# GpSimd constant setup and its ordering before the later masking of the spatial-gating weights

A Trainium2 kernel in raw Bass, reviewed for correctness before it was run.

## The reference

~~~python
import math
import jax, jax.numpy as jnp
from jax import lax
import numpy as np
D_MODEL = 2048
BATCH = 1
SEQ = 256
DEPTH = 2
CHUNK = 64
N_MIXERS = 2
N_ATTN_LAYERS = (DEPTH + 1) // 2
N_SGU_LAYERS = DEPTH // 2
HEAD_DIM = 64
N_HEADS = D_MODEL // HEAD_DIM
N_KV_HEADS = 4
GROUP = N_HEADS // N_KV_HEADS
Q_WIDTH = N_HEADS * HEAD_DIM
KV_WIDTH = N_KV_HEADS * HEAD_DIM
QKV_WIDTH = Q_WIDTH + 2 * KV_WIDTH
WINDOW = 128
WINDOW_CHUNKS = WINDOW // CHUNK
BAND = WINDOW_CHUNKS * CHUNK
ROT_DIM = HEAD_DIM // 4
ROPE_THETA = 500000.0
NEG_INF = -1e30
SGU_BLOCK = 128
SGU_WIDTH = D_MODEL
SGU_GROUPS = 8
SGU_GROUP_DIM = SGU_WIDTH // SGU_GROUPS
D_FF = 4 * D_MODEL
NORM_EPS = 1e-6
POS_OFFSET_MAX = 65536
kernel_name = "hybrid_swa_sink_gmlp_trunk"
def rms_norm(x, g):
    xf = x.astype(jnp.float32)
    y = xf * lax.rsqrt(jnp.mean(xf * xf, axis=-1, keepdims=True) + NORM_EPS)
    return (y * g.astype(jnp.float32)).astype(x.dtype)
def partial_rotary(t, cos, sin):
    half = ROT_DIM // 2
    tr = t[..., :ROT_DIM].astype(jnp.float32)
    t1, t2 = tr[..., :half], tr[..., half:]
    rot = jnp.concatenate([t1 * cos - t2 * sin, t2 * cos + t1 * sin], axis=-1)
    return jnp.concatenate([rot.astype(t.dtype), t[..., ROT_DIM:]], axis=-1)
def chunk_band(t):
    parts = []
    for s in range(WINDOW_CHUNKS - 1, -1, -1):
        if s == 0:
            parts.append(t)
        else:
            pad = [(0, 0), (s, 0)] + [(0, 0)] * (t.ndim - 2)
            parts.append(jnp.pad(t[:, :-s], pad))
    return jnp.concatenate(parts, axis=2)
def sliding_window_sink_attention(h, positions, w_qkv, w_o, sinks):
    B, S, _ = h.shape
    n_chunks = S // CHUNK
    qkv = h @ w_qkv
    q = qkv[..., :Q_WIDTH].reshape(B, S, N_HEADS, HEAD_DIM)
    k = qkv[..., Q_WIDTH:Q_WIDTH + KV_WIDTH].reshape(B, S, N_KV_HEADS, HEAD_DIM)
    v = qkv[..., Q_WIDTH + KV_WIDTH:].reshape(B, S, N_KV_HEADS, HEAD_DIM)
    inv_freq = ROPE_THETA ** (-jnp.arange(0, ROT_DIM, 2, dtype=jnp.float32) / ROT_DIM)
    ang = positions.astype(jnp.float32)[..., None] * inv_freq
    cos = jnp.cos(ang)[:, :, None, :]
    sin = jnp.sin(ang)[:, :, None, :]
    q = partial_rotary(q, cos, sin)
    k = partial_rotary(k, cos, sin)
    q = q.reshape(B, n_chunks, CHUNK, N_KV_HEADS, GROUP, HEAD_DIM).astype(jnp.float32)
    kb = chunk_band(k.reshape(B, n_chunks, CHUNK, N_KV_HEADS, HEAD_DIM)).astype(jnp.float32)
    vb = chunk_band(v.reshape(B, n_chunks, CHUNK, N_KV_HEADS, HEAD_DIM)).astype(jnp.float32)
    shift_j = (WINDOW_CHUNKS - 1) - jnp.arange(BAND) // CHUNK
    valid = jnp.arange(n_chunks)[:, None] >= shift_j[None, :]
    scale = 1.0 / math.sqrt(HEAD_DIM)
    scores = jnp.einsum('bcqkgd,bcjkd->bckgqj', q, kb) * scale
    scores = jnp.where(valid[None, :, None, None, None, :], scores, NEG_INF)
    sink = sinks.astype(jnp.float32).reshape(1, 1, N_KV_HEADS, GROUP, 1, 1)
    m = jnp.maximum(jnp.max(scores, axis=-1, keepdims=True), sink)
    p = jnp.exp(scores - m)
    probs = p / (jnp.sum(p, axis=-1, keepdims=True) + jnp.exp(sink - m))
    o = jnp.einsum('bckgqj,bcjkd->bcqkgd', probs, vb)
    o = o.reshape(B, S, Q_WIDTH).astype(h.dtype)
    return o @ w_o
def chunked_spatial_gating(h, w_in, ln_g, ln_b, w_s, b_s):
    B, S, _ = h.shape
    z = jax.nn.gelu(h @ w_in)
    u, v = z[..., :SGU_WIDTH], z[..., SGU_WIDTH:]
    vf = v.astype(jnp.float32)
    mu = jnp.mean(vf, axis=-1, keepdims=True)
    var = jnp.mean(jnp.square(vf - mu), axis=-1, keepdims=True)
    vn = (vf - mu) * lax.rsqrt(var + NORM_EPS) * ln_g.astype(jnp.float32) + ln_b.astype(jnp.float32)
    vn = vn.reshape(B, S // SGU_BLOCK, SGU_BLOCK, SGU_GROUPS, SGU_GROUP_DIM)
    cidx = jnp.arange(SGU_BLOCK) // CHUNK
    mask = cidx[None, :] <= cidx[:, None]
    ws = jnp.where(mask[None], w_s.astype(jnp.float32), 0.0)
    sv = jnp.einsum('gij,bnjgc->bnigc', ws, vn) + b_s.astype(jnp.float32).T[:, :, None]
    gated = u.astype(jnp.float32) * sv.reshape(B, S, SGU_WIDTH)
    return gated.astype(h.dtype) @ w_out_placeholder_guard(w_s, gated) if False else None
def w_out_placeholder_guard(a, b):
    return a
def sgu_mixer(h, w_in, ln_g, ln_b, w_s, b_s, w_out):
    B, S, _ = h.shape
    z = jax.nn.gelu(h @ w_in)
    u, v = z[..., :SGU_WIDTH], z[..., SGU_WIDTH:]
    vf = v.astype(jnp.float32)
    mu = jnp.mean(vf, axis=-1, keepdims=True)
    var = jnp.mean(jnp.square(vf - mu), axis=-1, keepdims=True)
    vn = (vf - mu) * lax.rsqrt(var + NORM_EPS) * ln_g.astype(jnp.float32) + ln_b.astype(jnp.float32)
    vn = vn.reshape(B, S // SGU_BLOCK, SGU_BLOCK, SGU_GROUPS, SGU_GROUP_DIM)
    cidx = jnp.arange(SGU_BLOCK) // CHUNK
    mask = cidx[None, :] <= cidx[:, None]
    ws = jnp.where(mask[None], w_s.astype(jnp.float32), 0.0)
    sv = jnp.einsum('gij,bnjgc->bnigc', ws, vn) + b_s.astype(jnp.float32).T[:, :, None]
    gated = u.astype(jnp.float32) * sv.reshape(B, S, SGU_WIDTH)
    return gated.astype(h.dtype) @ w_out
def squared_relu_mlp(h, w_up, w_down):
    return jnp.square(jax.nn.relu(h @ w_up)) @ w_down
def setup_inputs(seed: int = 0) -> dict:
    key = jax.random.key(seed)
    ks = jax.random.split(key, 16)
    f32 = jnp.float32
    x = jax.random.normal(ks[0], (BATCH, SEQ, D_MODEL), f32)
    offsets = jax.random.randint(ks[1], (BATCH, 1), 0, POS_OFFSET_MAX, dtype=jnp.int32)
    positions = offsets + jnp.arange(SEQ, dtype=jnp.int32)[None, :]
    norm_gains = 1.0 + 0.05 * jax.random.normal(ks[2], (DEPTH, 4, D_MODEL), f32)
    attn_w_qkv = jax.random.normal(ks[3], (N_ATTN_LAYERS, D_MODEL, QKV_WIDTH), f32) * D_MODEL ** -0.5
    attn_w_o = jax.random.normal(ks[4], (N_ATTN_LAYERS, Q_WIDTH, D_MODEL), f32) * Q_WIDTH ** -0.5
    attn_sinks = jax.random.normal(ks[5], (N_ATTN_LAYERS, N_HEADS), f32)
    sgu_w_in = jax.random.normal(ks[6], (N_SGU_LAYERS, D_MODEL, 2 * SGU_WIDTH), f32) * D_MODEL ** -0.5
    sgu_ln_g = 1.0 + 0.05 * jax.random.normal(ks[7], (N_SGU_LAYERS, SGU_WIDTH), f32)
    sgu_ln_b = 0.02 * jax.random.normal(ks[8], (N_SGU_LAYERS, SGU_WIDTH), f32)
    sgu_w_s = jax.random.normal(ks[9], (N_SGU_LAYERS, SGU_GROUPS, SGU_BLOCK, SGU_BLOCK), f32) * SGU_BLOCK ** -0.5
    sgu_b_s = 0.1 * jax.random.normal(ks[10], (N_SGU_LAYERS, SGU_GROUPS, SGU_BLOCK), f32)
    sgu_w_out = jax.random.normal(ks[11], (N_SGU_LAYERS, SGU_WIDTH, D_MODEL), f32) * SGU_WIDTH ** -0.5
    mlp_w_up = jax.random.normal(ks[12], (DEPTH, D_MODEL, D_FF), f32) * D_MODEL ** -0.5
    mlp_w_down = jax.random.normal(ks[13], (DEPTH, D_FF, D_MODEL), f32) * D_FF ** -0.5
    return {"x": x, "positions": positions, "norm_gains": norm_gains,
            "attn_w_qkv": attn_w_qkv, "attn_w_o": attn_w_o, "attn_sinks": attn_sinks,
            "sgu_w_in": sgu_w_in, "sgu_ln_g": sgu_ln_g, "sgu_ln_b": sgu_ln_b,
            "sgu_w_s": sgu_w_s, "sgu_b_s": sgu_b_s, "sgu_w_out": sgu_w_out,
            "mlp_w_up": mlp_w_up, "mlp_w_down": mlp_w_down}
def reference(x, positions, norm_gains, attn_w_qkv, attn_w_o, attn_sinks,
              sgu_w_in, sgu_ln_g, sgu_ln_b, sgu_w_s, sgu_b_s, sgu_w_out,
              mlp_w_up, mlp_w_down):
    h = x
    for i in range(DEPTH):
        g = norm_gains[i]
        j = i // N_MIXERS
        a = rms_norm(h, g[0])
        if i % N_MIXERS == 0:
            a = sliding_window_sink_attention(a, positions, attn_w_qkv[j], attn_w_o[j], attn_sinks[j])
        else:
            a = sgu_mixer(a, sgu_w_in[j], sgu_ln_g[j], sgu_ln_b[j], sgu_w_s[j], sgu_b_s[j], sgu_w_out[j])
        h = h + rms_norm(a, g[1])
        c = squared_relu_mlp(rms_norm(h, g[2]), mlp_w_up[i], mlp_w_down[i])
        h = h + rms_norm(c, g[3])
    return h
_drawn_inputs = setup_inputs
def setup_inputs(seed=0):
    import zlib
    import numpy as np
    out = dict(_drawn_inputs(seed))
    spreads = {}
    factors = {'attn_sinks': 6.809, 'sgu_ln_b': 5.769}
    for name, (base, spread) in spreads.items():
        noise = np.random.default_rng([zlib.crc32(name.encode()), seed]).standard_normal(out[name].shape)
        drawn = base * np.exp(spread * noise) if base else spread * noise
        out[name] = __import__('jax').numpy.asarray(drawn.astype(out[name].dtype))
    for name, factor in factors.items():
        out[name] = (out[name] * factor).astype(out[name].dtype)
    return out
~~~

## The kernel before

This version failed with a data race:

~~~text
RaceCondition: Serialization hazard (Pool instruction with Q7 core 4 writing SBUF partitions 64-79 then Pool instruction with Q7 core 0 writing SBUF partitions 64-79): the earlier instruction is Pool instruction #16 and engine Pool is only synchronized with Pool instructions through #15 when the current instruction issues; two Q7 cores both reading, or both writing, the same 16 SBUF partitions at the same time can corrupt data and hang the Pool engine (seen on trn2 hardware). Make the Pool engine wait for the earlier instruction's completion before it issues the current one.
Earlier instruction:
I-1198 :  PL Memset wait:S[small_filled]>=1 out=[dt.float32@gain_rows_set:[[128, 128], [1, 128]]] mode=Const constant=1065353216  update:S[consts_made]++1
Current instruction:
I-1205 :  PL Memset out=[dt.float32@work_set+198656:[[3072, 64], [128, 8], [1, 64]]] mode=Const constant=0  update:S[ws_masked]++1
~~~

Parts that the change does not touch are left out, as marked.

~~~python
import math
from contextlib import ExitStack, contextmanager
import numpy as np
import concourse.bass as bass
from concourse import mybir
F32 = mybir.dt.float32
F32R = mybir.dt.float32r
I32 = mybir.dt.int32
ALU = mybir.AluOpType
ACT = mybir.ActivationFunctionType
AX_X = mybir.AxisListType.X
P = 128
SEQ = 256
TOK = SEQ // P
D = 2048
KB = D // P
COL = 512
NB = D // COL
SLAB_KB = 2
SLAB = SLAB_KB * COL
RAW_SLOTS = 4
SLOTS = 8
LEAD = 3
PAIRS = KB // SLAB_KB // 2
QUARTERS = 4
HEADS, HD, KVH = 32, 64, 4
GROUP = HEADS // KVH
PAIRED = GROUP // 2
CHUNK = 64
ROT = HD // 4
HALF = ROT // 2
THETA = 500000.0
SG = 8
SGD = D // SG
EPS = 1e-6
SCALE = 1.0 / math.sqrt(HD)
UNIT = [(0, 0), (1, 0), (2, 0), (0, 1), (1, 1), (2, 1), (3, 0), (3, 1)]
UNITS = len(UNIT)
B_KV, B_Q, B_WO = 0, 1, 5
B_MLP0 = B_WO + NB
B_V = B_MLP0 + 2 * NB * QUARTERS
B_U, B_OUT = B_V + NB, B_V + 2 * NB
B_MLP1 = B_V + 3 * NB
BLOCKS = B_MLP1 + 2 * NB * QUARTERS
T_MLP0 = 2 * UNITS
T_V = T_MLP0 + TOK
W_BLOCKS = NB * QUARTERS - 1
T_U = T_V + UNITS
T_MLP1 = T_U + 2 * NB + UNITS
TWO_PI = 2 * math.pi
# ... lines 51 to 53 left out
ROUNDER = 1.5 * 2.0 ** 23
PI_MAX = float(np.nextafter(np.float32(math.pi), np.float32(0)))
# ... lines 56 to 69 left out
def trunk(nc, x, positions, gains, w_qkv, w_o, sinks, w_in, ln_g, ln_b, w_s, b_s, w_out, w_up, w_down, out):
    ctx = ExitStack()
    with ctx:
        def sb(name, shape, dt=F32):
            return ctx.enter_context(nc.sbuf_tensor(name, shape, dt))
        def bank(name):
            return ctx.enter_context(nc.psum_tensor(name, [P, COL], F32))
        def sem(name):
            return ctx.enter_context(nc.semaphore(name))
        h = sb("h", [P, TOK, D])
        y = sb("y", [P, TOK, D])
        a = sb("a", [P, KB, 2, SEQ], F32R)
        b_hi = sb("b_hi", [P, KB, SEQ], F32R)
        b_lo = sb("b_lo", [P, KB, SEQ], F32R)
        w_raw = sb("w_raw", [P, RAW_SLOTS, SLAB])
        w_hi = sb("w_hi", [P, SLOTS, SLAB], F32R)
        w_lo = sb("w_lo", [P, SLOTS, SLAB], F32R)
        gain = sb("gain", [P, D])
        s = sb("s", [P, TOK, COL])
        work = sb("work", [P, 3072])
        ident = sb("ident", [P, P])
        gain_rows = sb("gain_rows", [P, P])
        gain_cols = sb("gain_cols", [P, 8 * KB])
        warm = sb("warm", [P, 1])
        bs_rows = sb("bs_rows", [SG, P])
        bs_cols = sb("bs_cols", [P, SG])
        ssq = sb("ssq", [P, TOK, NB])
        pre_ssq = sb("pre_ssq", [P, 2, TOK])
        sum_sq = sb("sum_sq", [P, TOK])
        mean_sq = sb("mean_sq", [P, TOK])
        root = sb("root", [P, TOK])
        r_in = sb("r_in", [P, TOK])
        r_out = sb("r_out", [P, TOK])
        pos_i = sb("pos_i", [P, TOK], I32)
        pos_f = sb("pos_f", [P, TOK])
        freq = sb("freq", [P, HALF])
        ang = sb("ang", [P, TOK, HALF])
        turns = sb("turns", [P, 2, TOK, HALF])
        red = sb("red", [P, 2, TOK, HALF])
        sincos = sb("sincos", [P, 2, TOK, HALF])
        rot = sb("rot", [P, 4, TOK, GROUP, HALF])
        rot_flat = rot[:, :, :, :, :].rearrange("p i t h n -> p (i t h n)")
        r_diag = rot_flat[:, 0:SEQ].rearrange("p (t n) -> p t n", t=TOK)
        r_all = rot_flat[:, SEQ:2 * SEQ]
        ones = gain_rows
        sink_rows = sb("sink_rows", [P, KVH * 2, 2])
        neg_sink = sb("neg_sink", [P, KVH, 2, 2])
        mx = sb("mx", [P, 2, PAIRED])
        neg_max = sb("neg_max", [P, 2, PAIRED])
        sink_arg = sb("sink_arg", [P, 2, PAIRED])
        sink_exp = sb("sink_exp", [P, 2, PAIRED])
        p_sum = sb("p_sum", [P, 2, PAIRED])
        den = sb("den", [P, 2, PAIRED])
        r_den = sb("r_den", [P, 2, PAIRED])
        stats = sb("stats", [P, TOK, NB, 6])
        moments = sb("moments", [P, TOK, 2])
        a_hi, a_lo = a[:, :, 0, :], a[:, :, 1, :]
        yf = y[:, :, :].rearrange("p t n -> p (t n)")
        k_sb = yf[:, 0:1024].rearrange("p (t n) -> p t n", t=TOK)
        kT = yf[:, 1024:2048].rearrange("p (g n) -> p g n", g=KVH)
        qT = yf[:, 2048:3072].rearrange("p (c h n) -> p c h n", c=4, h=PAIRED)
        k_cur = yf[:, 3072:3072 + SEQ]
        probs = [buf[:, 0:1024].rearrange("p (b n) -> p b n", b=2) for buf in (work, gain)]
        pT = work[:, 1024:2048].rearrange("p (b n) -> p b n", b=2)
        v_band = work[:, 2048:2816].rearrange("p (v n) -> p v n", v=3)
        v_cur = work[:, 2816:3008].rearrange("p (v n) -> p v n", v=3)
        ws_raw = s[:, :, :].rearrange("p t (g n) -> p (t g) n", n=P)
        lnb = work[:, 0:D]
        wsT = work[:, D:D + SG * P].rearrange("p (g n) -> p g n", g=SG)
        accs, ts, scores, os = (ctx.enter_context(nc.psum_tensor(name, [P, 2, COL], F32))
                                for name in ("acc", "t", "scores", "o"))
        acc, tb, sc, ob = ([banks[:, 0, :], banks[:, 1, :]] for banks in (accs, ts, scores, os))
        up_banks = [(ts, accs), (scores, os)]
        junk = ob[1]
        x_landed = [sem(f"x_landed{i}") for i in range(UNITS)]
        gains_landed = sem("gains_landed")
        pos_landed = sem("pos_landed")
        sinks_landed = sem("sinks_landed")
        ws_landed = sem("ws_landed")
        row_landed = [sem(f"row_landed{i}") for i in range(6)]
        slab_landed = [sem(f"slab_landed{i}") for i in range(RAW_SLOTS)]
        out_stored = sem("out_stored")
        consts_made = sem("consts_made")
        hi_made = sem("hi_made")
        lo_made = sem("lo_made")
        slab_used = sem("slab_used")
        half_done = sem("half_done")
        acc_free = sem("acc_free")
        t_filled = sem("t_filled")
        t_hi = sem("t_hi")
        t_lo = sem("t_lo")
        h_ready = sem("h_ready")
        squared = sem("squared")
        r_diag_made = sem("r_diag_made")
        r_filled = sem("r_filled")
        r_spread = sem("r_spread")
        low_copied = sem("low_copied")
        rectified = sem("rectified")
        b_hi_made = sem("b_hi_made")
        b_ready = sem("b_ready")
        y_squared = sem("y_squared")
        y_scaled = sem("y_scaled")
        norm_sum = sem("norm_sum")
        norm_mean = sem("norm_mean")
        norm_root = sem("norm_root")
        norm_done = sem("norm_done")
        small_filled = sem("small_filled")
        small_copied = sem("small_copied")
        angles_made = sem("angles_made")
        sincos_made = sem("sincos_made")
        qkv_evac = sem("qkv_evac")
        rotated = sem("rotated")
        kt_filled = sem("kt_filled")
        kt_copied = sem("kt_copied")
        qt_filled = sem("qt_filled")
        qt_copied_act = sem("qt_copied_act")
        qt_copied_dve = sem("qt_copied_dve")
        cur_copied = sem("cur_copied")
        scores_made = sem("scores_made")
        max_made = sem("max_made")
        exp_made = sem("exp_made")
        probs_made = sem("probs_made")
        pt_filled = sem("pt_filled")
        pt_copied = sem("pt_copied")
        o_filled = sem("o_filled")
        o_hi = sem("o_hi")
        o_lo = sem("o_lo")
        ws_masked = sem("ws_masked")
        normed = sem("normed")
        gates_made = sem("gates_made")
        gates_ready = sem("gates_ready")
        gated = sem("gated")
        out_ready = sem("out_ready")
        dve_chain = sem("dve_chain")
        block = ctx.enter_context(nc.Block())
        def at_least(eng, sem_, value):
            if not isinstance(value, int) or value > 0:
                eng.wait_ge(sem_, value)
        def product_done(eng, blk, t):
            if t == 0:
                eng.wait_ge(half_done, blk + 1)
            else:
                eng.wait_ge(slab_used, (blk + 1) * (2 * PAIRS))
        def up_tiles(p):
            return s[:, p, :].rearrange("p (f n) -> p f n", f=2)
        def w_index(layer, q, j):
            return q * NB + (W_BLOCKS * layer + j - 1)
        def keys(c):
            return (CHUNK, 0) if c == 0 else (2 * CHUNK, (c - 1) * CHUNK)
        def slab_ahead(blk, i):
            i = i + 2 * LEAD
            return (blk, i) if i < 2 * PAIRS else (blk + 1, i - 2 * PAIRS)
        @block.sync
        def _(sp):
            def load_x(n):
                pair, t = UNIT[n]
                f = slice(pair * COL, (pair + 1) * COL)
                sp.dma_start(h[:, t, f], x[0].rearrange("(t p) n -> p t n", p=P)[:, t, f]).then_inc(x_landed[n], 16)
            def load_block(blk, w, col, kb0=0, slabs=range(2 * PAIRS)):
                rows = w.rearrange("(k p) n -> p k n", p=P)
                for i in slabs:
                    at_least(sp, lo_made, blk * (2 * PAIRS) + (i + 1 - RAW_SLOTS))
                    src = rows[:, bass.ds(kb0 + i * SLAB_KB, SLAB_KB), bass.ds(col, COL)]
                    sp.dma_start(w_raw[:, i % RAW_SLOTS, :].rearrange("p (k n) -> p k n", k=SLAB_KB), src
                                 ).then_inc(slab_landed[i % RAW_SLOTS], 16)
            def load_mlp(base, layer):
                for q0, q1 in ((0, 1), (1, QUARTERS)):
                    with sp.Fori(q0, q1) as q:
                        with sp.Fori(0, NB) as j:
                            load_block(q * (2 * NB) + j + base, w_up[layer], q * D + j * COL)
                        with sp.Fori(0, NB) as j:
                            load_block(q * (2 * NB) + j + (base + NB), w_down[layer], j * COL, q * KB)
            for units, slabs in (([0], (0, 2)), ([1], (2, 3)), ([2, 3], (3, 4)), ([4], (4, 6)), ([5, 6, 7], (6, 8))):
                for n in units:
                    load_x(n)
                load_block(B_KV, w_qkv[0], D, slabs=range(*slabs))
            with sp.Fori(0, NB) as j:
                load_block(j + B_Q, w_qkv[0], j * COL)
            with sp.Fori(0, NB) as j:
                load_block(j + B_WO, w_o[0], j * COL)
            load_mlp(B_MLP0, 0)
            with sp.Fori(0, NB) as j:
                load_block(j + B_V, w_in[0], j * COL + D)
            with sp.Fori(0, NB) as j:
                load_block(j + B_U, w_in[0], j * COL)
            with sp.Fori(0, NB) as j:
                load_block(j + B_OUT, w_out[0], j * COL)
            load_mlp(B_MLP1, 1)
            for n in range(UNITS):
                t, c = n // NB, n % NB
                f = slice(c * COL, (c + 1) * COL)
                sp.wait_ge(out_ready, n + 1)
                sp.dma_start(out[0, t * P:(t + 1) * P, f], h[:, t, f]).then_inc(out_stored, 16)
            sp.wait_ge(out_stored, 16 * UNITS)
        @block.gpsimd
        def _(pool):
            nc.gpsimd.memset(ident[:, :], 0.0).then_inc(consts_made, 1)
            pool.wait_ge(consts_made, 1)
            nc.gpsimd.affine_select(out=ident[:, :], in_=ident[:, :], compare_op=ALU.not_equal, fill=1.0,
                                    base=0, pattern=[[-1, P]], channel_multiplier=1).then_inc(consts_made, 1)
            for i in range(HALF):
                f = float(np.float32(THETA) ** np.float32(-2.0 * i / ROT))
                nc.gpsimd.memset(freq[:, i:i + 1], f).then_inc(consts_made, 1)
            pool.wait_ge(small_filled, 1)
            nc.gpsimd.memset(ones[:, :], 1.0).then_inc(consts_made, 1)
            def load_row(n, dst, row):
                pool.dma_start(dst, row.partition_broadcast(P)).then_inc(row_landed[n], 16)
            pool.wait_ge(pt_filled, 2 * KVH)
            load_row(0, gain[:, :], gains[0, 1])
            pool.dma_start(bs_rows[:, :], b_s[0]).then_inc(ws_landed, 16)
            pool.wait_ge(y_scaled, 2 * NB)
            load_row(1, gain[:, :], gains[0, 3])
            load_row(3, lnb, ln_b[0])
            nc.gpsimd.memset(wsT[CHUNK:P, :, 0:CHUNK], 0.0).then_inc(ws_masked, 1)
            pool.wait_ge(y_scaled, 4 * NB)
            pool.wait_ge(h_ready, 2 * UNITS)
            load_row(2, gain[:, :], ln_g[0])
            pool.dma_start(ws_raw, w_s[0].rearrange("g i j -> i g j")).then_inc(ws_landed, 16)
            pool.wait_ge(normed, 2 * NB)
            load_row(4, gain[:, :], gains[1, 1])
            pool.wait_ge(y_scaled, 6 * NB)
            load_row(5, gain[:, :], gains[1, 3])
        @block.tensor
        def _(pe):
            def multiply_slab(blk, x_hi, x_lo, i, t, early=False):
                if i == 0:
                    at_least(pe, acc_free, blk * 2 + (-2 if early else t - 1))
                if t == 0:
                    pe.wait_ge(lo_made, blk * (2 * PAIRS) + (i + 1))
                for k in range(SLAB_KB):
                    kb = i * SLAB_KB + k
                    tok = slice(t * P, (t + 1) * P)
                    col = slice(k * COL, (k + 1) * COL)
                    w1, w2 = w_hi[:, i % SLOTS, col], w_lo[:, i % SLOTS, col]
                    nc.tensor.matmul(acc[t][:, :], lhsT=x_hi[:, kb, tok], rhs=w1, start=(kb == 0), stop=False)
                    nc.tensor.matmul(acc[t][:, :], lhsT=x_hi[:, kb, tok], rhs=w2, start=False, stop=False)
                    last = nc.tensor.matmul(acc[t][:, :], lhsT=x_lo[:, kb, tok], rhs=w1,
                                            start=False, stop=(kb == KB - 1))
                if t == 1:
                    last.then_inc(slab_used, 1)
                elif i == 2 * PAIRS - 1:
                    last.then_inc(half_done, 1)
            def multiply(blk, x_hi, x_lo, pair, t, between=None, early=False):
                multiply_slab(blk, x_hi, x_lo, 2 * pair, t, early=early)
                if between:
                    between()
                multiply_slab(blk, x_hi, x_lo, 2 * pair + 1, t)
            def transpose_s(t, use, ready, count):
                pe.wait_ge(ready, count)
                at_least(pe, t_lo, (use - 1) * 4)
                for k in range(4):
                    last = nc.tensor.transpose(tb[t][:, k * P:(k + 1) * P], s[:, t, k * P:(k + 1) * P], ident[:, :])
                last.then_inc(t_filled, 1)
            def transpose_unit(n, use0, first_layer=False):
                pair, t = UNIT[n]
                if first_layer:
                    pe.wait_ge(x_landed[n], 16)
                else:
                    pe.wait_ge(h_ready, h_base[0] + n + 1)
                at_least(pe, t_lo, (use0 + n - 1) * 4)
                for k in range(4):
                    f = (4 * pair + k) * P
                    last = nc.tensor.transpose(tb[n % 2][:, k * P:(k + 1) * P], h[:, t, f:f + P], ident[:, :])
                last.then_inc(t_filled, 1)
            def last_block(blk, use0=None):
                for pair in (0, 1):
                    for t in range(TOK):
                        multiply(blk, b_hi, b_lo, pair, t)
                for t in range(TOK):
                    for i in range(4, 8):
                        if t == 1 and i == 7 and use0 is not None:
                            transpose_unit(0, use0)
                        multiply_slab(blk, b_hi, b_lo, i, t)
                if use0 is not None:
                    transpose_unit(1, use0)
            def first_block(blk, use0, first_layer=False):
                order = [(t, i) for t in range(TOK) for i in range(6)] + [(t, i) for t in range(TOK) for i in (6, 7)]
                units = {0: 2, 2: 3, 4: 4, 6: 5, 8: 6, 10: 7}
                if first_layer:
                    transpose_unit(0, use0, True)
                    transpose_unit(1, use0, True)
                for step, (t, i) in enumerate(order):
                    pe.wait_ge(t_lo, (use0 + UNIT.index((i // 2, t))) * 4 + (i % 2 + 1) * SLAB_KB)
                    multiply_slab(blk, a_hi, a_lo, i, t)
                    if step in units:
                        transpose_unit(units[step], use0, first_layer)
                h_base[0] += 0 if first_layer else UNITS
            h_base = [0]
            def plain_block(blk, x_hi, x_lo, hooks=None, between=None):
                for pair in range(PAIRS):
                    for half in range(TOK):
                        multiply(blk, x_hi, x_lo, pair, half, (between or {}).get((pair, half)))
                        for step in (hooks or {}).get((pair, half), ()):
                            step()
            def transpose_q(g, t):
                pe.wait_ge(rotated, g * TOK + (t + 2))
                for hp in range(PAIRED):
                    last = nc.tensor.transpose(tb[t][:, hp * P:(hp + 1) * P], s[:, t, hp * P:(hp + 1) * P],
                                               ident[:, :])
                last.then_inc(qt_filled, 1)
            def score(g, half):
                if half == 0:
                    pe.wait_ge(qt_copied_act, g + 1)
                    pe.wait_ge(cur_copied, g + 1)
                else:
                    pe.wait_ge(qt_copied_dve, g + 1)
                    pe.wait_ge(exp_made, g * 2 + 1)
                for i in range(2):
                    c = 2 * half + i
                    nk, k0 = keys(c)
                    for e in range(2):
                        for a in range(2):
                            row = slice(e * HD, (e + 1) * HD)
                            last = nc.tensor.matmul(scores[:, e, (2 * i + a) * P:(2 * i + a) * P + nk],
                                                    lhsT=qT[row, c, 2 * a:2 * a + 2, :].rearrange("p h n -> p (h n)"),
                                                    rhs=k_cur[row, k0:k0 + nk], start=True, stop=True)
                last.then_inc(scores_made, 1)
            def transpose_p(g, half):
                pe.wait_ge(probs_made, g * 2 + (half + 1))
                for i in (1, 0):
                    nk, _ = keys(2 * half + i)
                    for m in range(PAIRED):
                        last = nc.tensor.transpose(tb[i][0:nk, m * P:(m + 1) * P],
                                                   probs[half][:, i, m * P:m * P + nk], ident[:, :])
                last.then_inc(pt_filled, 1)
            def weigh_v(g, half):
                pe.wait_ge(pt_copied, g * 2 + (half + 1))
                at_least(pe, o_lo, g * 2 + half)
                for i in (1, 0):
                    c = 2 * half + i
                    nk, _ = keys(c)
                    for e in range(2):
                        last = nc.tensor.matmul(ob[i][e * HD:(e + 1) * HD, 0:256], lhsT=v_cur[0:nk, (0, 0, 1, 2)[c], :],
                                                rhs=pT[0:nk, i, e * 256:(e + 1) * 256], start=True, stop=True)
                last.then_inc(o_filled, 1)
            def attend(blk, g, x_hi, x_lo, in_o=False):
                transpose_q(g, 0)
                steps = {
                    (0, 0): [lambda: transpose_q(g, 1), lambda: score(g, 0)],
                    (1, 0): [lambda: score(g, 1)],
                    (1, 1): [lambda: transpose_p(g, 0)],
                    (2, 0): [lambda: weigh_v(g, 0)],
                    (2, 1): [lambda: transpose_p(g, 1)],
                    (3, 0): [lambda: weigh_v(g, 1)],
                }
                between = {}
                if in_o:
                    steps[2, 1] += [lambda: pe.wait_ge(o_lo, 2 * KVH - 1)]
                    between[3, 0] = lambda: weigh_v(g, 1)
                    steps[3, 0] = [lambda: pe.wait_ge(o_lo, 2 * KVH)]
                plain_block(blk, x_hi, x_lo, steps, between)
            def mlp(base, layer, use0, then):
                def first_to_b(t):
                    transpose_s(t, use0 + UNITS + t, squared, layer * TOK + t + 1)
                def spread_r(blk):
                    pe.wait_ge(consts_made, 3 + HALF)
                    pe.wait_ge(r_diag_made, layer + 1)
                    pe.wait_ge(acc_free, blk * 2)
                    nc.tensor.matmul(acc[0][:, 0:SEQ], lhsT=ones[:, :],
                                     rhs=rot_flat[:, 0:SEQ], start=True, stop=True
                                     ).then_inc(r_filled, 1)
                def up_block(q, blk, j):
                    banks = [pair[:, f, :] for pair in up_banks[j % 2] for f in range(2)]
                    for i in range(2 * PAIRS):
                        pe.wait_ge(lo_made, blk * (2 * PAIRS) + (i + 1))
                        for f in range(4):
                            if i == 0 and f == 0:
                                pe.wait_ge(acc_free, blk * 2 - 2)
                            if i == 0 and f >= 2 and j == 0:
                                pe.wait_ge(acc_free, blk * 2 + (f - 3))
                            for k in range(SLAB_KB):
                                kb = i * SLAB_KB + k
                                col = slice(k * COL + f * P, k * COL + (f + 1) * P)
                                nc.tensor.matmul(banks[f], lhsT=w_hi[:, i % SLOTS, col],
                                                 rhs=a[:, kb, :, :].rearrange("p c n -> p (c n)"),
                                                 start=(kb == 0), stop=False)
                                last = nc.tensor.matmul(banks[f][:, 0:SEQ], lhsT=w_lo[:, i % SLOTS, col],
                                                        rhs=a[:, kb, 0, :], start=False, stop=(kb == KB - 1))
                            if i == 2 * PAIRS - 1 and f == 1:
                                last.then_inc(half_done, 1)
                        last.then_inc(slab_used, 1)
                        if isinstance(q, int) and q == 0 and j == 1:
                            if i < TOK:
                                first_to_b(i)
                            elif i == TOK:
                                spread_r(blk)
                def quarter(q, blk, first, then=None, last=False):
                    if first:
                        first_block(blk, use0)
                    for j in range(1 if first else 0, NB):
                        if first and j == 2:
                            pe.wait_ge(t_lo, 4 * (use0 + UNITS + TOK))
                            pe.wait_ge(r_spread, layer + 1)
                        up_block(q, blk + j, j)
                    first_down(q, blk + NB)
                    with pe.Fori(1, NB - 1 if last else NB) as j:
                        plain_block(blk + (NB + j), b_hi, b_lo)
                    if last:
                        last_block(blk + 2 * NB - 1, then)
                def first_down(q, blk):
                    for pair in range(PAIRS):
                        pe.wait_ge(b_ready, 2 * w_index(layer, q, pair + 1))
                        for half in range(TOK):
                            multiply(blk, b_hi, b_lo, pair, half, early=True)
                quarter(0, base, True)
                with pe.Fori(1, QUARTERS - 1) as q:
                    quarter(q, q * (2 * NB) + base, False)
                quarter(QUARTERS - 1, base + (QUARTERS - 1) * 2 * NB, False, then, True)
            pe.wait_ge(consts_made, 2)
            pe.wait_ge(gains_landed, 16)
            nc.tensor.transpose(sc[0][:, 0:P], gain_rows[:, :], ident[:, :]).then_inc(small_filled, 1)
# ... lines 481 to 538 left out
        def _(act):
# ... lines 540 to 700 left out
            act.dma_start(gain_rows[:, :], gains.rearrange("l i (k p) -> (l i k) p", p=P)).then_inc(gains_landed, 16)
            act.wait_ge(consts_made, 2)
            nc.scalar.activation(warm[:, :], ident[:, 0:1], ACT.Sqrt)
            act.wait_ge(small_filled, 1)
# ... lines 705 to 831 left out
        def _(dve):
# ... lines 833 to 1028 left out
            def rotary_angles():
                dve.wait_ge(pos_landed, 16)
                dve.wait_ge(consts_made, 2 + HALF)
                link(nc.vector.tensor_copy(pos_f[:, :], pos_i[:, :]))
                for t in range(TOK):
# ... lines 1034 to 1051 left out
            def rotate(x, tiles, heads):
                t1, t2 = x[:, :, :, 0:HALF], x[:, :, :, HALF:ROT]
                n = tiles.stop - tiles.start
                sin, cos = (sincos[:, i, tiles].unsqueeze(2).to_broadcast([P, n, heads, HALF]) for i in range(2))
                part = [rot[:, i, tiles, 0:heads, :] for i in range(4)]
                nc.vector.tensor_tensor(part[0], t1, cos, ALU.mult)
# ... lines 1058 to 1117 left out
            LINKS = 2 * 4 + TOK
# ... lines 1119 to 1217 left out
INS = ("x", "positions", "norm_gains", "attn_w_qkv", "attn_w_o", "attn_sinks", "sgu_w_in", "sgu_ln_g", "sgu_ln_b",
       "sgu_w_s", "sgu_b_s", "sgu_w_out", "mlp_w_up", "mlp_w_down")
def kernel(**inputs):
# ... lines 1221 to 1224 left out
    for name in INS:
        a = np.ascontiguousarray(inputs[name])
        arrays[f"in_{name}"] = a
        args.append(nc.dram_tensor(f"in_{name}", a.shape, mybir.dt.from_np(a.dtype), kind="ExternalInput").ap())
    out = nc.dram_tensor("out_0", arrays["in_x"].shape, F32, kind="ExternalOutput").ap()
# ... lines 1230 to 1233 left out
~~~

## The change

The GpSimd program builds the identity, the rotary frequencies and, once the gain rows have been transposed, an all-ones matrix in the same buffer. Later it zeroes the masked block of the transposed spatial weights in `work`. The change makes the engine wait on `consts_made` for its own last constant before it goes on. The wsT memset, whose 64 partitions are served by other Q7 cores, then cannot overlap the ones memset.

~~~diff
--- before.py
+++ after.py
@@ -271,8 +271,9 @@
                 f = float(np.float32(THETA) ** np.float32(-2.0 * i / ROT))
                 nc.gpsimd.memset(freq[:, i:i + 1], f).then_inc(consts_made, 1)
             pool.wait_ge(small_filled, 1)
             nc.gpsimd.memset(ones[:, :], 1.0).then_inc(consts_made, 1)
+            pool.wait_ge(consts_made, 3 + HALF)
             def load_row(n, dst, row):
                 pool.dma_start(dst, row.partition_broadcast(P)).then_inc(row_landed[n], 16)
             pool.wait_ge(pt_filled, 2 * KVH)
             load_row(0, gain[:, :], gains[0, 1])
~~~

## The check

The check is the build for the chip, then a run in the instruction-level simulator with its race detector on. The run must end, and the outputs must be finite and agree with the reference within bounds. The ways it can end:

A. it passes
B. a data race: two accesses to the same memory (SBUF, PSUM or DRAM) that nothing orders, a PSUM bank conflict among them
C. a semaphore race: a wait that different increments can meet, or an increment or clear that is not ordered with a wait and can change what the wait sees
D. deadlock or hang: instructions wait on each other for ever, whether the build finds the cycle, the simulator stops, or the run times out
E. NaN or inf turns up in an output or on the way
F. wrong values: finite, but they differ from the reference by more than the check allows
G. a read of memory that was never written or still holds another tile's data, or an access out of bounds
H. the build refuses the kernel: no space, an operand or instruction that the hardware rules do not allow, or a check of the builder such as low-precision accumulation
I. the chip stops the program with an error

## The review, before the run

**The reported hazard.** `memset(ones)` covers 128 partitions, so core 4 writes partitions 64-79. The wsT memset starts at partition 64 and spans 64 partitions, so the tool assigns 64-79 to core 0. The Trainium skill's GPSIMD reference says that consecutive Pool instructions do not hold the Q7 cores back from one another. A wait on the producer's semaphore is therefore the right remedy.

**Count.** HALF is 16 // 2 = 8. The increments of `consts_made` are 1 (ident memset), 1 (affine_select), 8 (freq) and 1 (ones), which makes 11. The new `pool.wait_ge(consts_made, 3 + HALF)` asks for 11, so every visible increment must have arrived, the ones memset included. PE's `spread_r` uses the same number, and DVE's `2 + HALF` = 10 stops just before ones. All visible increments come from Pool, and nothing visible clears the semaphore.

**Deadlock.** The ones memset already sat behind `pool.wait_ge(small_filled, 1)`. PE signals that after `consts_made >= 2` and `gains_landed >= 16`, and neither needs anything past the new wait. The wait adds only the memset's own completion.

**Other Pool pairs.**
- ident memset to affine_select is ordered by `wait_ge(consts_made, 1)`.
- The freq memsets and the ones memset span all 128 partitions, so each core keeps its own 16.
- The wsT memset is the last Pool compute instruction; only DMAs and waits follow, so the reported kind of hazard has no second instance.

**ones over gain_rows.** The ACT-queue DMA fills the buffer, PE transposes it and signals `small_filled`, and then Pool overwrites it. `spread_r` reads it after 11. Nothing visible rewrites it before layer 1.

**wsT over v_band and v_cur.** Columns 2048-3007 of `work` held attention values. Pool waits for `y_scaled >= 2 * NB`, the norm after the W_o product, and PE issues the last slabs of that product after every `weigh_v`. The zeroed block has j >= 64 and i < 64, which is the masked region. The consumer of `ws_masked` and the copy into the rest of wsT are not shown; that copy must leave this block alone.

**gain, lnb, s.** Row 0 waits for `pt_filled >= 8`, after the last probs read. Rows 1, 2, 4 and 5 wait for `y_scaled` 8, `y_scaled` 16, `normed` 8 and `y_scaled` 24. lnb replaces probs and pT after attention. `ws_raw` takes over `s` after `y_scaled >= 16` and `h_ready >= 16`.

**MLP, which runs after the point where the last run stopped.**
- `up_block` alternates ts/accs and scores/os. Its `blk * 2 - 2` wait covers the block two back. For j == 0 the accs banks wait `blk * 2 - 1` and `blk * 2`, matching the last down block.
- `spread_r` writes acc[0] after `acc_free >= 2 * (base + 1)`, so the first block is evacuated. The next user, j == 2, waits `r_spread`.
- `first_down` waits `b_ready >= 2 * w_index(layer, q, pair + 1)`. For q = 0 and pair 0 in layer 0 that is 0, and the j == 2 wait on `t_lo` covers that data.
- `half_done` and `slab_used` gain 1 and 8 per block in both forms, as `product_done` expects.
- The 512-column product of hi and lo tokens fills exactly one bank, with `start` on kb 0 only.

**Numerics and memory.** The change alters no data. The large buffers sum to about 205 KiB per partition, under the roughly 208 KiB usable, and the previous version already built.

**Least trust.** The hidden ACT and DVE programs after the first norm deserve the least. `junk` is os[1], which `up_block` writes at j == 1. r_diag and r_all share the rotary scratch. The last run stopped before it checked either of these, or the wsT copy. No visible line contradicts them.

A 0.70, B 0.14, C 0.03, D 0.04, E 0.01, F 0.05, G 0.02, H 0.01, I 0.00

Forecast: A.

## The result

The version passed the check. It also gave the right result on a Trainium2 chip.

## Why

The earlier run decides where the fault lay. Its report names the ones memset (Pool instruction #16, partitions 64-79 on core 4). It then names the wsT memset, `out=[dt.float32@work_set+198656:[[3072, 64], [128, 8], [1, 64]]]`, with the same partitions on core 0. The offset is 64 * 3072 + 2048, so it is `wsT[CHUNK:P, :, 0:CHUNK]`, starting at partition 64. The two memsets share no bytes: one fills `gain_rows`, the other `work`. What they share is a group of 16 partitions served by different Q7 cores. The Trainium skill's GPSIMD page says a Pool instruction does not hold back the next one across cores, so program order alone was no protection.

The report's "only synchronized with Pool instructions through #15" fits the waits. Before the wsT memset Pool does wait, for `y_scaled` at 2 * NB = 8, which is the attention norm. The visible wait on this counter in the rotary code behind that chain is `dve.wait_ge(consts_made, 2 + HALF)`, which is 10. Those ten are the ident memset, the affine_select and the eight freq memsets. The ones memset is the eleventh. The visible wait that covers it is PE's `pe.wait_ge(consts_made, 3 + HALF)` in `spread_r`, which belongs to the MLP after that norm. So long waits on other engines lay between the two memsets, and none of them carried the eleventh increment.

The added `pool.wait_ge(consts_made, 3 + HALF)` asks for 11, which is 1 + 1 + 8 + 1 over the visible increments. It can be met only when every one has arrived, the ones memset included. It stands after the ones memset and before the wsT memset. With 2 + HALF the wait could be met by the first ten and the hazard would remain (not run). With 4 + HALF it would ask for a twelfth increment that no visible line gives, and Pool would stop there (not run). Placed below the wsT memset it would come too late (not run).

The wait closes no cycle. In Pool's code the ones memset stands just above it and behind `pool.wait_ge(small_filled, 1)`. PE gives `small_filled` after `consts_made` 2 and `gains_landed` 16, neither of which needs anything below the new line.

The other Pool pairs were already safe. The ident memset and the affine_select are split by `pool.wait_ge(consts_made, 1)`, and every constant before the wsT memset covers all 128 partitions, so each core keeps its own 16. The wsT memset is the only one that starts elsewhere.

The passing run also covers what came after the earlier stop: the MLPs, the spatial gating and the second layer. In the visible code the riskiest reuse is `acc[0]`. `spread_r` writes it after `pe.wait_ge(acc_free, blk * 2)`, and the up block at j == 2, which uses `accs` next, first takes `pe.wait_ge(r_spread, layer + 1)`. Without that wait no line shown is known to keep its matmuls from overwriting the spread sums while they were still being read (not run).

The evidence does not settle whether the overlap would ever have happened on a chip in this kernel, since the ones memset is issued long before the wsT memset. It also does not show how the left-out consumer of `ws_masked` is ordered, beyond the fact that the run accepted it.

## On a chip

A simulator pass rests on the detector's rule for which Q7 core serves which partitions and not on how far the cores really drift apart, so it leaves the real overlap open; the chip run gave the right result, but a clean run cannot show that the wait was needed. This rests on the race report, which says that two cores writing the same 16 partitions at once can corrupt data and hang the Pool engine, as seen on trn2 hardware, and on the Trainium skill's GPSIMD page, which says stale reads between cores were measured on trn2.

## The review in hindsight

The review chose A and was right. Two steps decided it. The first was the count: "The increments of `consts_made` are 1 (ident memset), 1 (affine_select), 8 (freq) and 1 (ones), which makes 11". The second was the check that `small_filled` needs nothing past the new wait. Its search for a second pair, "The wsT memset is the last Pool compute instruction", closed the likeliest way for the same report to return.

One step was left short. The review noted that DVE's `2 + HALF` "stops just before ones" but did not tie this to the report's "through #15". That would have shown why Pool's wait on `y_scaled` had not already ordered the pair, and why 11 was the first count that could. The chances it kept on B and F were placed on lines that are left out, which was fair.

## What to carry to other kernels

A wait on another engine in between does not help if its chain stops short of that instruction's completion. For a wait on a shared counter, add up the increments: the target must be out of reach of those that can land before the producer's, and within reach of all of them together.
